# A change to a kernel

A Trainium2 kernel in raw Bass for eight cores. Each change is traced through the code before it is run; then its result is given, and at the end why.

## The inputs

From the reference program:

~~~python
D_MODEL = 1024
BATCH = 1
SEQ = 1024
DEPTH = 1
DEC_BATCH = 1
DEC_SEQ = 64
PAST_LEN = 1024
CHUNK = 64
HEAD_DIM = 64
N_HEADS = (D_MODEL // 2) // HEAD_DIM
ATT_DIM = N_HEADS * HEAD_DIM
CONV_DIM = D_MODEL // 2
CONV_W = 3
MIX_DIM = ATT_DIM + CONV_DIM
IN_DIM = 4 * ATT_DIM + N_HEADS + 4 * CONV_DIM
SPLIT_POINTS = (ATT_DIM, 2 * ATT_DIM, 3 * ATT_DIM, 4 * ATT_DIM, 4 * ATT_DIM + N_HEADS,
                4 * ATT_DIM + N_HEADS + CONV_DIM, 4 * ATT_DIM + N_HEADS + 2 * CONV_DIM,
                4 * ATT_DIM + N_HEADS + 3 * CONV_DIM)
Q_BLOCK = 128
ATTN_SCALE = HEAD_DIM ** -0.5
EPS = 1e-6
NEG = -1e30
kernel_name = "fox_shortconv_parallel_hybrid_step"
_drawn_inputs = setup_inputs
def setup_inputs(seed: int = 0) -> dict:
    key = jax.random.key(seed)
    ks = jax.random.split(key, 16)
    f32 = jnp.float32
    x_prompt = jax.random.normal(ks[0], (BATCH, SEQ, D_MODEL), f32)
    x_sample = jax.random.normal(ks[1], (DEC_BATCH, DEC_SEQ, D_MODEL), f32)
    cache_k = jax.random.normal(ks[2], (DEPTH, DEC_BATCH, PAST_LEN, N_HEADS, HEAD_DIM), f32)
    cache_v = jax.random.normal(ks[3], (DEPTH, DEC_BATCH, PAST_LEN, N_HEADS, HEAD_DIM), f32)
    cache_logf = jax.nn.log_sigmoid(3.0 + jax.random.normal(ks[4], (DEPTH, DEC_BATCH, PAST_LEN, N_HEADS), f32))
    state_conv = 0.5 * jax.random.normal(ks[5], (DEPTH, DEC_BATCH, CONV_W - 1, CONV_DIM), f32)
    norm_g = 1.0 + 0.01 * jax.random.normal(ks[6], (DEPTH, D_MODEL), f32)
    w_in = jax.random.normal(ks[7], (DEPTH, D_MODEL, IN_DIM), f32) * D_MODEL ** -0.5
    b_f = jax.random.uniform(ks[8], (DEPTH, N_HEADS), f32, minval=1.0, maxval=6.0)
    q_norm_g = 1.0 + 0.01 * jax.random.normal(ks[9], (DEPTH, HEAD_DIM), f32)
    k_norm_g = 1.0 + 0.01 * jax.random.normal(ks[10], (DEPTH, HEAD_DIM), f32)
    conv_w = jax.random.normal(ks[11], (DEPTH, CONV_W, CONV_DIM), f32) * CONV_W ** -0.5
    att_out_g = 1.0 + 0.01 * jax.random.normal(ks[12], (DEPTH, ATT_DIM), f32)
    conv_out_g = 1.0 + 0.01 * jax.random.normal(ks[13], (DEPTH, CONV_DIM), f32)
    w_out = jax.random.normal(ks[14], (DEPTH, MIX_DIM, D_MODEL), f32) * (0.5 * MIX_DIM ** -0.5)
    return {"x_prompt": x_prompt, "x_sample": x_sample, "cache_k": cache_k, "cache_v": cache_v,
            "cache_logf": cache_logf, "state_conv": state_conv, "norm_g": norm_g, "w_in": w_in,
            "b_f": b_f, "q_norm_g": q_norm_g, "k_norm_g": k_norm_g, "conv_w": conv_w,
            "att_out_g": att_out_g, "conv_out_g": conv_out_g, "w_out": w_out}
def setup_inputs(seed=0):
    import zlib
    import numpy as np
    out = dict(_drawn_inputs(seed))
    spreads = {}
    factors = {'cache_logf': 27.115,
     'state_conv': 9.285,
     'norm_g': 3.817,
     'q_norm_g': 8.0,
     'k_norm_g': 5.107,
     'att_out_g': 64.0,
     'conv_out_g': 64.0}
    for name, (base, spread) in spreads.items():
        noise = np.random.default_rng([zlib.crc32(name.encode()), seed]).standard_normal(out[name].shape)
        drawn = base * np.exp(spread * noise) if base else spread * noise
        out[name] = __import__('jax').numpy.asarray(drawn.astype(out[name].dtype))
    for name, factor in factors.items():
        out[name] = (out[name] * factor).astype(out[name].dtype)
    return out
~~~

## The kernel

This version passes the check below. Parts that the changes do not touch are left out, as marked.

~~~python
from contextlib import ExitStack
import concourse.bass as bass
from concourse import mybir
ALU = mybir.AluOpType
ACT = mybir.ActivationFunctionType
AX = mybir.AxisListType.X
F32 = mybir.dt.float32
F32R = mybir.dt.float32r
BF16 = mybir.dt.bfloat16
NCORES = 8
P = 128
DM = 1024
KD = DM // P
NH = 8
HD = 64
AD = NH * HD
CD = 512
CJ = CD // P
SEQ = 1024
NS = 64
QS = 10
PAST = 1024
PB = SEQ // P
OWN = PB - 1
NT = PB
NEW = PB
NB = 2 * PB + 1
EPS = 1e-6
HALO = 2
YC = P + QS
UC = P + HALO + QS
OC = HALO + UC
S0 = P
KVF = 2 * AD + NH
# ... lines 35 to 37 left out
V_C = AD - V_B
NOWN = 24
KINDS = [("q", j) for j in range(CJ)] + [(k, j) for j in range(CJ) for k in "ChB"] + [("g", j) for j in range(CJ)] + [
# ... lines 41 to 44 left out
for _name, _n in (("gx", KD), ("gq", 1), ("gk", 1), ("gk_row", HD), ("ga_g", CJ), ("gc_g", CJ), ("tap", CJ * 3), ("past", CJ * 2),
                  ("b_bc", NH), ("vis", NB), ("bias", NB)):
    SMALL[_name] = (sum(n for _, n in SMALL.values()), _n)
NSMALL = sum(n for _, n in SMALL.values())
TILES = list(range(PB))
XK = 2
W_FIRST = CHUNKS[0][1]
HALVES = [(slice(0, HD), slice(HD, P)), (slice(HD, P), slice(0, HD))]
WARM = 12
QUAD = 32
# ... lines 55 to 58 left out
def build(nc, x_tiles, x_rows, x_own, w_kvf, w_blocks, small, squares, masks, cached_kt, cached_v,
          cached_lf, y_t, k_own, v_own, lf_own, k_new, v_new, lf_new, last_u):
    ctx = ExitStack()
    with ctx:
        LIMIT = 229368
        def region(first, end=LIMIT):
            spot = [first]
            def put(name, shape, dt):
                size = 2 if dt == BF16 else 4
                for n in shape[1:]:
                    size *= n
                t = nc.alloc_sbuf_tensor_at(name, shape, dt, offset=spot[0])
                spot[0] += (size + 31) // 32 * 32
                assert spot[0] <= end, (name, spot[0], end)
                return t
            return put, spot
        put, spot = region(16512)
# ... lines 76 to 82 left out
        sel_s = put("sel_s", [P, P], F32R)
# ... lines 84 to 110 left out
        own_at = spot[0]
        scratch = put("scratch", [P, KD * OC], F32)
        own_sq = scratch[:, :].rearrange("p (k n) -> p k n", k=KD)
        q_f = scratch[:, 0:CJ * YC].rearrange("p (j n) -> p j n", j=CJ)
        q_sq = scratch[:, CJ * YC:2 * CJ * YC].rearrange("p (j n) -> p j n", j=CJ)
        gates, _ = region(own_at, spot[0])
        gc = gates("gc", [P, CJ, YC], F32)
        ga = gates("ga", [P, CJ, YC], F32)
        z_at = spot[0]
        z = put("z", [P, CJ, YC], F32)
        masks_f = region(z_at, spot[0])[0]("masks_f", [P, MASKS], F32)
        z_inv = put("z_inv", [P, YC], F32)
        conv_at = spot[0]
        z_sq = put("z_sq", [P, CJ, YC], F32)
        conv, _ = region(conv_at, spot[0])
# ... lines 126 to 128 left out
        a_sq = region(conv_at, spot[0])[0]("a_sq", [P, CJ, YC], F32)
        qp_hi = put("qp_hi", [P, NH, P], F32R)
        qp_lo = put("qp_lo", [P, NH, P], F32R)
        qs = put("qs", [P, CJ, QUAD], F32)
        kt = put("kt", [P, NH, SEQ], F32R)
        kt_new = put("kt_new", [P, CJ, NS], F32)
        v_at = spot[0]
        v_sb = put("v_sb", [P, NT, AD], F32)
        k_fresh = region(v_at + K_NEW_IN * AD * 4, v_at + PB * AD * 4)[0]("k_fresh", [NS, AD], F32)
        keys_at = spot[0]
        k_sq = put("k_sq", [P, AD], F32)
        kn = put("kn", [P, 2, AD], F32)
        keys_end = spot[0]
        w_raw = put("w_raw", [P, RAW, KVF], F32)
        ring_at = spot[0]
        ring = put("ring", [P, SLOTS - RAW, KD * P], F32)
        early, _ = region(ring_at + KD * P * 4, spot[0])
        xr1 = early("xr1", [P, KD * P], F32)
        xo = early("xo", [P, KD, OC], F32)
        first = spot[0]
        put, spot = region(first)
        x_at = first + 2 * KD * KVF * 4
        w_hi = put("w_hi", [P, KD, KVF], F32R)
        w_lo = put("w_lo", [P, KD, KVF], F32R)
        xh = put("xh", [P, 2, KD * 2 * P], F32R)
        xr0 = put("xr0", [P, KD * P], F32)
        xt = put("xt", [P, DM], F32)
# ... lines 156 to 162 stand in the diff
        before = put("before", [P, NB, NH], F32)
        neg_c = put("neg_c", [P, NB, NH], F32)
        neg_c2 = put("neg_c2", [P, NB, NH, 2], F32)
        p_s = put("p_s", [P, PAST + NS], F32)
        sums_end = spot[0]
        pt_s = put("pt_s", [P, PB + 1, P], F32)
        prob = put("prob", [P, 2, SEQ], F32)
        pt = put("pt", [P, 2, PB, 2, P], F32)
        assert spot[0] <= x_at + KD * 2 * P * 4
        o_s = put("o_s", [P, P], F32)
        att_t = put("att_t", [P, CJ, YC], F32)
        a_inv = put("a_inv", [P, YC], F32)
# ... lines 175 to 181 stand in the diff
        ps = ctx.enter_context(nc.psum_tensor("ps", [P, 8, 512], F32))
        sem = lambda name: ctx.enter_context(nc.semaphore(name))
        consts_loaded = sem("consts_loaded")
        small_loaded = sem("small_loaded")
        x_first_loaded = [sem("x_first_loaded_0"), sem("x_first_loaded_1")]
        x_loaded = [sem("x_loaded_0"), sem("x_loaded_1")]
        xt_loaded = sem("xt_loaded")
        xo_loaded = sem("xo_loaded")
        raw_loaded = [sem(f"raw_loaded_{i}") for i in range(RAW)]
        block_loaded = [sem(f"block_loaded_{i}") for i in range(SLOTS)]
        cache_k_loaded = [sem("cache_k_loaded_0"), sem("cache_k_loaded_1")]
# ... lines 193 to 198 stand in the diff
        u_stored = sem("u_stored")
        y_stored = sem("y_stored")
        consts_made = sem("consts_made")
        pads_made = sem("pads_made")
        dve_chain = sem("dve_chain")
        w_first_high = sem("w_first_high")
        w_first_low = sem("w_first_low")
        x_first_high = sem("x_first_high")
        x_first_low = sem("x_first_low")
        x_high_made = sem("x_high_made")
        x_low_made = sem("x_low_made")
        x_squared = sem("x_squared")
        x_rooted = sem("x_rooted")
        x_inverted = sem("x_inverted")
        w_high_made = sem("w_high_made")
# ... lines 214 to 222 left out
        kt_low_made = sem("kt_low_made")
# ... lines 224 to 233 left out
        q_squared = sem("q_squared")
        q_summed = sem("q_summed")
        q_rooted = sem("q_rooted")
        q_scaled = sem("q_scaled")
        q_high_made = sem("q_high_made")
        q_ready = sem("q_ready")
        u_kept = sem("u_kept")
        z_squared = sem("z_squared")
        z_summed = sem("z_summed")
        z_rooted = sem("z_rooted")
        z_normed = sem("z_normed")
        gates_made = sem("gates_made")
        z_gated = sem("z_gated")
        f_step = sem("f_step")
        lf_made = sem("lf_made")
# ... lines 249 to 254 stand in the diff
        c_taken_dve = sem("c_taken_dve")
        scored = sem("scored")
        max_made = sem("max_made")
        exp_made = sem("exp_made")
        p_scaled = sem("p_scaled")
        p_turned = sem("p_turned")
        p_taken_dve = sem("p_taken_dve")
        p_taken_act = sem("p_taken_act")
        sample_den_made = sem("sample_den_made")
        sample_p_taken = sem("sample_p_taken")
        sample_weighed = sem("sample_weighed")
        o_taken = sem("o_taken")
        o_turned = sem("o_turned")
        sample_put = sem("sample_put")
        weighed = sem("weighed")
# ... lines 270 to 295 left out
            return NOWN + OUT_ITEMS.index((branch, n // 2))
        def block_ready(b):
            return block_loaded[slot(b)], 16 * ((b + RAW) // SLOTS + (slot(b) >= RAW))
        def block_used(b):
            if b < NOWN:
                return block_made, b + 1
            branch, m = OUT_ITEMS[b - NOWN]
            return (out_z_made if branch == "z" else out_a_made), 2 * m + 2
        def own_cols(kind):
            return slice(0, OC) if kind in "Ch" else slice(HALO, HALO + YC)
        def score_bank(i):
            return 3 if i % 2 else 0
        Z_BANKS = [2, 2, 2, 2, 0, 1, 2, 3]
        A_BANKS = [0, 1, 2, 3, 4, 5, 0, 1]
        def x_view(p):
# ... lines 311 to 316 stand in the diff
            dve = C_GROUPS[g][3]
            return (c_taken_dve if dve else c_taken_act), sum(C_GROUPS[n][3] == dve for n in range(g + 1))
        program = ctx.enter_context(nc.Block())
        @program.sync
        def _(sp):
            def load_x(p):
                t = TILES[p]
                if p >= 2:
                    sp.wait_ge(x_low_made, p if p > 2 else 1)
                sp.dma_start(x_raw(p), x_tiles[t]).then_inc(x_loaded[p % 2], 16)
            def load_x_part(p, k0, k1, loaded):
                sp.dma_start(x_raw(p)[:, k0:k1, :], x_tiles[TILES[p]][:, k0:k1, :]).then_inc(loaded, 16)
            def load_xt(p):
                t = TILES[p]
                if p:
                    sp.wait_ge(x_squared, p)
                sp.dma_start(xt[:, :], x_rows[t * P:(t + 1) * P, :]).then_inc(xt_loaded, 16)
            def load_w(k):
                if k >= RAW:
                    sp.wait_ge(w_low_made, k - RAW + 1)
                sp.dma_start(w_raw[:, k % RAW, :], w_kvf[:, k, :]).then_inc(raw_loaded[k % RAW], 16)
            def load_block(b):
                i = slot(b)
                if b >= SLOTS:
                    sp.wait_ge(*block_used(b - SLOTS))
                elif i < RAW:
                    sp.wait_ge(w_low_made, KD)
                elif i == RAW + 1:
                    sp.wait_ge(x_low_made, 2)
# ... lines 346 to 351 stand in the diff
            load_x_part(1, 0, XK, x_first_loaded[1])
            load_w(1)
            load_x_part(0, XK, KD, x_loaded[0])
            load_w(2)
            load_x_part(1, XK, KD, x_loaded[1])
            load_w(3)
            sp.dma_start(xo[:, :, :], x_own).then_inc(xo_loaded, 16)
            load_w(4)
            sp.dma_start(squares_f[:, :], squares).then_inc(consts_loaded, 16)
            sp.dma_start(masks_f[:, :], masks).then_inc(consts_loaded, 16)
            load_w(5)
            load_xt(0)
            load_w(6)
            load_w(7)
            load_block(0)
# ... lines 367 to 380 left out
                if p == 3:
                    sp.wait_ge(k_gained, 1)
                    sp.dma_start(k_new, k_fresh[:, :]).then_inc(k_stored, 16)
                    sp.wait_ge(vf_taken, 1)
                    sp.dma_start(v_new, v_sb[0:NS, 0, :]).then_inc(v_stored, 16)
            for b in range(3 * LAST - 1, NOWN):
                load_block(b)
            sp.wait_ge(chunk_made, 3 * LAST)
            sp.wait_ge(x_low_made, NT)
            sp.wait_ge(x_squared, NT)
            for half in (1, 0):
                cols = slice(half * 512, (half + 1) * 512)
                sp.dma_start(ckt[:, :, cols], cached_kt[:, :, cols]).then_inc(cache_k_loaded[half], 16)
            for b in range(NOWN, NOWN + 2):
                load_block(b)
# ... lines 396 to 401 stand in the diff
            sp.dma_start(v_own, v_sb[:, OWN, :]).then_inc(v_stored, 16)
            load_block(NOWN + 3)
            sp.dma_start(y_out[:, :, :], x_own[:, :, HALO:HALO + YC]).then_inc(residual_loaded, 16)
            sp.wait_ge(u_kept, 2 * CJ)
            sp.dma_start(last_u, u_last[:, :, :]).then_inc(u_stored, 16)
# ... lines 407 to 412 stand in the diff
                sp.wait_ge(y_made, min(j + 2, NOUT - 1))
                if j + 2 == NOUT:
                    sp.wait_ge(y_last_made, 1)
                sp.dma_start(y_t[:, j:j + 2, :], y_out[:, j:j + 2, :]).then_inc(y_stored, 16)
            sp.wait_ge(k_stored, 32)
            sp.wait_ge(v_stored, 32)
            sp.wait_ge(lf_stored, 32)
            sp.wait_ge(u_stored, 16)
            sp.wait_ge(y_stored, 16 * NOUT // 2)
        @program.scalar
        def _(act):
            def x_high(p):
                act.wait_ge(x_loaded[p % 2], 16 * (p // 2 + 1))
                if p >= 2:
                    act.wait_ge(chunk_made, 3 * (p - 1))
# ... lines 428 to 452 left out
            def square_b(p):
# ... lines 454 to 456 left out
                act.activation(k_sq[:, K_A:AD], bank[:, 0:K_B], ACT.Square).then_inc(k_squared, 1)
# ... lines 458 to 461 left out
            def k_root(p):
# ... lines 463 to 465 left out
                act.activation(k_rms[:, t, :], k_ss[:, t, :], ACT.Sqrt, scale=1.0 / HD, bias=k_eps[:, t:t + 1]).then_inc(k_rooted, 1)
            def take_vf(p):
# ... lines 468 to 471 left out
                act.activation(v_sb[:, t, V_B:AD], bank[:, 0:V_C], ACT.Copy, scale=x_inv[:, t:t + 1])
                act.activation(fx[:, t, :], bank[:, V_C:V_C + NH], ACT.Copy, scale=x_inv[:, t:t + 1]).then_inc(vf_taken, 1)
            def kt_high(p):
# ... lines 475 to 479 left out
                for odd, (r, _) in enumerate(HALVES):
                    ins = act.copy(kt[r, odd:NH:2, t * P:(t + 1) * P], bank[r])
                ins.then_inc(kt_high_made, 1)
# ... lines 483 to 514 left out
            for p in range(2, LAST):
# ... lines 516 to 518 left out
                if p == 4:
                    act.wait_ge(q_summed, 2)
                    for n in range(2):
                        act.activation(q_sq[:, 2 * n:2 * n + 2, :], ps[:, 6 + n, 0:2 * YC].rearrange("p (j n) -> p j n", n=YC), ACT.Sqrt,
                                       scale=1.0 / HD, bias=eps_c[:, :]).then_inc(q_rooted, 1)
# ... lines 524 to 534 left out
                if p == 3:
                    act.wait_ge(block_taken, CJ)
                    act.activation(q_sq, q_f, ACT.Square).then_inc(q_squared, 1)
                if p == 5:
                    act.wait_ge(q_scaled, 1)
                    for odd, (r, other) in enumerate(HALVES):
                        for to in (r, other):
                            ins = act.copy(qp_hi[to, odd:NH:2, :], q_f[r, :, 0:P])
                    ins.then_inc(q_high_made, 1)
# ... lines 544 to 559 left out
            def take_c(g):
                s0, s1, bank, dve = C_GROUPS[g]
                if not dve:
                    act.wait_ge(c_turned, g + 1)
                    act.wait_ge(c_cleared, 1)
                    act.copy(neg_ct[0:2 * NH, s0 * P:s1 * P], ps[0:2 * NH, bank, 0:(s1 - s0) * P]).then_inc(c_taken_act, 1)
            def soft_sample():
                act.wait_ge(max_made, 1)
                act.activation(p_s[:, :], ps[:, S_BANK:S_BANK + 3, :].rearrange("p b n -> p (b n)")[:, 0:PAST + NS], ACT.Exp,
# ... lines 569 to 576 left out
            def p_second(i):
# ... lines 578 to 580 left out
                act.copy(pt[:, i // 2 % 2, CJ:PB, i % 2, :], ps[:, 6, :].rearrange("p (b n) -> p b n", n=P)).then_inc(p_taken_act, 1)
# ... lines 582 to 593 left out
            act.copy(pt_s[0:NS, NEW, :], ps[0:NS, 6, 0:P]).then_inc(p_taken_act, 1)
# ... lines 595 to 605 left out
                if i in (5, 7):
                    att_high(i // 2 - 2)
            p_second(NH - 1)
            att_high(2)
            act.activation(warm[:, :], eps_c[:, :], ACT.Sqrt)
            att_high(3)
            act.wait_ge(a_summed, 1)
            act.activation(a_inv[:, :], ps[:, 6, 0:YC], ACT.Sqrt, scale=1.0 / AD, bias=eps_c[:, :]).then_inc(a_rooted, 1)
        @program.gpsimd
        def _(pool):
            pool.memset(ones_f[:, :], 1.0).then_inc(pads_made, 1)
            pool.memset(qs[:, :, :], 0.0).then_inc(pads_made, 1)
            pool.memset(lf[:, NEW, :], 0.0).then_inc(pads_made, 1)
            pool.memset(head_ones[:, :], 0.0).then_inc(pads_made, 1)
            pool.memset(qp_lo[:, :, :].bitcast(F32), 0.0).then_inc(pads_made, 1)
            pool.wait_ge(pads_made, 5)
            pool.memset(head_ones[0:HD, 0:HD], 1.0).then_inc(pads_made, 1)
            pool.memset(head_ones[HD:P, HD:P], 1.0).then_inc(pads_made, 1)
            pool.wait_ge(pads_made, 7)
            pool.wait_ge(own_squared, 1)
            for n, half in enumerate((CJ, 2, 1)):
                if n:
                    pool.wait_ge(own_folded, n)
                pool.tensor_tensor(own_sq[:, 0:half, :], own_sq[:, 0:half, :], own_sq[:, half:2 * half, :], ALU.add).then_inc(own_folded, 1)
            def fold(squares, folded, ready):
                for j in range(1, CJ):
                    pool.wait_ge(ready, j + 1)
                    if j > 1:
                        pool.wait_ge(folded, j - 1)
                    pool.tensor_tensor(squares[:, 0, :], squares[:, 0, :], squares[:, j, :], ALU.add).then_inc(folded, 1)
            fold(z_sq, z_folded, z_squared)
            pool.wait_ge(chunk_made, 3 * NT)
            pool.memset(neg_ct[:, :].bitcast(F32), 0.0).then_inc(c_cleared, 1)
            fold(a_sq, a_folded, a_squared)
            for n in range(NOUT - 1):
                pool.wait_ge(out_z_put, n + 1)
                pool.wait_ge(y_normed, n + 1)
                pool.tensor_tensor(y_out[:, n, :], y_out[:, n, :], y_sum[:, n % 3, :], ALU.add).then_inc(y_made, 1)
        @program.vector
        def _(dve):
            done = [0]
            def link(ins):
                done[0] += 1
                ins.then_inc(dve_chain, 1)
                dve.wait_ge(dve_chain, done[0])
            def x_low(p):
                dve.wait_ge(x_high_made, p + 1)
                v = x_view(p)
                ks = slice(XK if p < 2 else 0, KD)
                dve.tensor_tensor(v[:, ks, 1, :], x_raw(p)[:, ks, :], v[:, ks, 0, :].bitcast(F32), ALU.subtract).then_inc(x_low_made, 1)
            def x_first(p):
                dve.wait_ge(x_first_high, p + 1)
                v = x_view(p)
                dve.tensor_tensor(v[:, 0:XK, 1, :], x_raw(p)[:, 0:XK, :], v[:, 0:XK, 0, :].bitcast(F32), ALU.subtract).then_inc(x_first_low, 1)
            def w_lower(k, c0=0, c1=KVF):
                high, low, n = (w_high_made, w_low_made, k + 1) if c1 == KVF else (w_first_high, w_first_low, 1)
                dve.wait_ge(high, n)
                dve.scalar_tensor_tensor(out=w_lo[:, k, c0:c1], in0=w_raw[:, k % RAW, c0:c1], scalar=gx[:, k:k + 1],
                                         in1=w_hi[:, k, c0:c1].bitcast(F32), op0=ALU.mult, op1=ALU.subtract).then_inc(low, 1)
# ... lines 665 to 673 left out
            def k_norm(p):
                t = TILES[p]
                heads = lambda a: a.rearrange("p (h d) -> p h d", d=HD)
# ... lines 677 to 680 left out
                na = K_A // HD
                for c, (h0, h1) in enumerate(((0, na), (na, NH))):
                    src = ps[:, chunk_bank(p, c), 0:(h1 - h0) * HD]
                    dve.tensor_tensor(heads(kn[:, p % 2, h0 * HD:h1 * HD]), heads(src),
                                      k_inv[:, t, h0:h1].unsqueeze(2).to_broadcast([P, h1 - h0, HD]), ALU.mult).then_inc(k_taken, 1)
                if t in (0, OWN):
# ... lines 687 to 689 left out
                    dve.tensor_tensor(heads(out[:, :]), heads(kn[0:r, p % 2, :]),
                                      gk_row[0:r, :].unsqueeze(1).to_broadcast([r, NH, HD]), ALU.mult).then_inc(k_gained, 1)
            def kt_low(p):
# ... lines 693 to 695 left out
                cols = slice(t * P, (t + 1) * P)
                for odd, (r, other) in enumerate(HALVES):
                    ins = dve.tensor_tensor(kt[other, odd:NH:2, cols], bank[r], kt[r, odd:NH:2, cols].bitcast(F32), ALU.subtract)
                ins.then_inc(kt_low_made, 1)
            def take_block(b):
                kind, j = KINDS[b]
                cols = own_cols(kind)
                got = ps[:, own_bank(b), 0:cols.stop - cols.start]
                dve.wait_ge(block_made, b + 1)
                if kind in "qag":
                    to = {"q": q_f, "a": ga, "g": gc}[kind]
# ... lines 707 to 710 left out
                if kind == "h":
                    for to, c0, n in ((0, 0, HALO + P), (HALO + P, HALO + YC, HALO), (UC - QS + HALO, HALO + P, QS)):
                        ins = dve.tensor_tensor(u_sb[:, to:to + n], got[:, c0:c0 + n], c_sb[:, c0:c0 + n], ALU.mult)
                    ins.then_inc(block_taken, 1)
                    dve.wait_ge(block_taken, b + 1)
                    s = slice(HALO + P, HALO + P + HALO)
# ... lines 717 to 723 left out
                if kind == "B":
                    dve.tensor_tensor(z[:, j, 0:P], got[:, 0:P], y_cv[:, 0:P], ALU.mult)
                    dve.tensor_tensor(z[:, j, S0:YC], got[:, S0:YC], y_cv[:, UC - QS:UC], ALU.mult).then_inc(block_taken, 1)
                    dve.wait_ge(block_taken, b + 1)
            def own_norm(k0, k1):
                for k in range(k0, k1):
                    ins = dve.scalar_tensor_tensor(out=ho[:, k, :], in0=xo[:, k, :], scalar=gx[:, k:k + 1], in1=r_own[:, :],
                                                   op0=ALU.mult, op1=ALU.mult)
                if k1 == KD:
                    ins.then_inc(own_normed, 1)
            def q_norm():
                dve.wait_ge(pads_made, 3)
                dve.wait_ge(q_rooted, 2)
                link(dve.reciprocal(q_sq, q_sq))
                link(dve.tensor_tensor(q_f, q_f, q_sq, ALU.mult))
                for j in range(CJ):
                    for half in range(2):
                        r = slice(half * HD, (half + 1) * HD)
                        ins = dve.tensor_scalar(qs[r, j, half * QS:(half + 1) * QS], q_f[r, j, S0:YC], gq_new[r, :], None, ALU.mult)
                ins.then_inc(q_ready, 1)
                dve.tensor_scalar(q_f[:, :, 0:P], q_f[:, :, 0:P], gq_prompt[:, :], None, ALU.mult).then_inc(q_scaled, 1)
# ... lines 745 to 755 left out
            link(dve.tensor_scalar(gq_new[:, :], gq[:, :], HD ** -0.5, None, ALU.mult))
# ... lines 757 to 771 left out
            dve.tensor_copy(sel_s[:, :], masks_f[:, P + NS:MASKS]).then_inc(consts_made, 1)
# ... lines 773 to 775 left out
            k_sum(1)
            k_norm(1)
            take_block(0)
            take_block(1)
            tok(2)
            for p in range(2, LAST):
                b = OWN_AT[p][0]
                if p == 2:
                    kt_low(0)
                    take_block(b)
                    x_low(3)
                    k_sum(p)
                    take_block(b + 1)
                    kt_low(1)
                else:
                    x_low(p + 1)
                    if p == 6:
# ... lines 793 to 800 stand in the diff
                    k_sum(p)
                    take_block(b + 1)
                k_norm(p)
                tok(p + 1)
                if p == 4:
                    q_norm()
                take_block(b + 2)
            dve.wait_ge(vf_taken, NT)
            link(dve.tensor_tensor(fx[:, :, :], fx[:, :, :], b_bc[:, :].unsqueeze(1).to_broadcast([P, NT, NH]), ALU.add))
            link(dve.tensor_scalar(f2[:, :, :], fx[:, :, :], -1.0, None, ALU.mult))
            dve.tensor_tensor(f1[:, :, :], fx[:, :, :], f2[:, :, :], ALU.min).then_inc(f_step, 1)
            take_block(17)
            kt_low(LAST - 1)
            dve.wait_ge(z_rooted, 1)
            link(dve.reciprocal(z_inv[:, :], z_inv[:, :]))
            dve.tensor_tensor(z[:, :, :], z[:, :, :], z_inv[:, :].unsqueeze(1).to_broadcast([P, CJ, YC]), ALU.mult).then_inc(z_normed, 1)
# ... lines 817 to 821 left out
            link(dve.tensor_tensor(f4[:, :, :], f2[:, :, :], f4[:, :, :], ALU.subtract))
            link(dve.tensor_tensor(f4[:, :, :], f4[:, :, :], f1[:, :, :], ALU.mult))
            link(dve.tensor_tensor(f3[:, :, :], f3[:, :, :], f4[:, :, :], ALU.add))
            dve.wait_ge(pads_made, 3)
            dve.scalar_tensor_tensor(out=lf[:, 0:PB, :], in0=fx[:, 0:PB, :], scalar=0.0, in1=f3[:, 0:PB, :], op0=ALU.min, op1=ALU.subtract)
            dve.scalar_tensor_tensor(out=lf[0:NS, NEW, :], in0=fx[0:NS, 0, :], scalar=0.0, in1=f3[0:NS, 0, :], op0=ALU.min,
                                     op1=ALU.subtract).then_inc(lf_made, 1)
# ... lines 829 to 831 left out
            dve.wait_ge(sums_made, 2)
            n = NB * NH
            link(dve.tensor_tensor(total[:, :, :], ps[:, 7, n:2 * n].rearrange("p (b h) -> p b h", h=NH),
                                   vis[:, :].unsqueeze(2).to_broadcast([P, NB, NH]), ALU.mult))
            link(dve.memset(before[:, 0:NEW + 2:NEW + 1, :], 0.0))
            for b in range(1, PB):
                link(dve.tensor_tensor(before[:, b:b + NEW + 2:NEW + 1, :], before[:, b - 1:b + NEW + 1:NEW + 1, :],
                                       total[:, b - 1:b + NEW + 1:NEW + 1, :], ALU.add))
            take_block(20)
            link(dve.tensor_tensor(before[:, NEW, :], before[:, NB - 1, :], total[:, NB - 1, :], ALU.add))
            link(dve.tensor_tensor(before[:, :, :], before[:, :, :], bias[:, :].unsqueeze(2).to_broadcast([P, NB, NH]), ALU.subtract))
            link(dve.scalar_tensor_tensor(out=neg_c[:, :, :], in0=ps[:, 7, 0:n].rearrange("p (b h) -> p b h", h=NH), scalar=-1.0,
                                          in1=before[:, :, :], op0=ALU.mult, op1=ALU.subtract))
            link(dve.tensor_copy(neg_c2[:, :, :, 0].bitcast(F32R), neg_c[:, :, :]))
            dve.tensor_tensor(neg_c2[:, :, :, 1], neg_c[:, :, :], neg_c2[:, :, :, 0], ALU.subtract).then_inc(neg_c_made, 1)
# ... lines 847 to 854 stand in the diff
            def take_c(g):
                s0, s1, bank, by_dve = C_GROUPS[g]
                if by_dve:
                    dve.wait_ge(c_turned, g + 1)
                    dve.wait_ge(c_cleared, 1)
                    dve.tensor_copy(neg_ct[0:2 * NH, s0 * P:s1 * P], ps[0:2 * NH, bank, 0:(s1 - s0) * P]).then_inc(c_taken_dve, 1)
            def top_sample():
                dve.wait_ge(scored, 1)
                dve.tensor_reduce(neg_max[:, NH:NH + 1], ps[:, S_BANK:S_BANK + 3, :].rearrange("p b n -> p (b n)")[:, 0:PAST + NS], AX,
                                  ALU.max, negate=True).then_inc(max_made, 1)
            def top(i):
                dve.wait_ge(scored, i + 2)
                s = score_bank(i)
                dve.tensor_reduce(neg_max[:, i:i + 1], ps[:, s:s + 2, :].rearrange("p b n -> p (b n)"), AX,
                                  ALU.max, negate=True).then_inc(max_made, 1)
# ... lines 870 to 895 left out
            for half, bank in enumerate((2, 7)):
                dve.tensor_copy(pt_s[:, CJ * half:CJ * half + CJ, :], ps[:, bank, :].rearrange("p (b n) -> p b n", n=P)).then_inc(
# ... lines 898 to 901 left out
            for i in range(2, NH):
                scale_p(i - 1)
                top(i)
                if i == 3:
                    dve.wait_ge(o_turned, 1)
                    for half in range(2):
                        r = slice(half * HD, (half + 1) * HD)
                        src = ps[r, 2, P:2 * P].rearrange("p (j n) -> p j n", n=QUAD)
                        ins = dve.tensor_copy(att_t[r, :, S0:YC], src[:, :, half * QS:(half + 1) * QS])
                    ins.then_inc(sample_put, 1)
                    dve.wait_ge(gates_made, 2)
                    dve.wait_ge(z_normed, 1)
                    for j in range(CJ):
                        ins = dve.scalar_tensor_tensor(out=z[:, j, :], in0=z[:, j, :], scalar=gc_g[:, j:j + 1], in1=gc[:, j, :],
                                                       op0=ALU.mult, op1=ALU.mult)
                    ins.then_inc(z_gated, 1)
# ... lines 918 to 946 left out
        def _(pe):
            def product(out, a_hi, a_lo, b_hi_, b_lo_, first, last):
                pe.matmul(out, a_hi, b_hi_, start=first, stop=False)
                pe.matmul(out, a_hi, b_lo_, start=False, stop=False)
                return pe.matmul(out, a_lo, b_hi_, start=False, stop=last)
            def chunk(p, c, k):
                c0, c1 = CHUNKS[c]
                x = x_view(p)
                w = slice(c0, c1)
# ... lines 956 to 966 left out
            def turn_k(p):
# ... lines 968 to 970 left out
                else:
                    pe.wait_ge(kt_low_made, p)
# ... lines 973 to 976 left out
            def own_block(b):
                w = block(b).rearrange("p (k n) -> p k n", k=KD)
                cols = own_cols(KINDS[b][0])
                out = ps[:, own_bank(b), 0:cols.stop - cols.start]
                pe.wait_ge(*block_ready(b))
                for k in range(KD):
                    m = pe.matmul(out, w[:, k, :], ho[:, k, cols], start=k == 0, stop=k == KD - 1)
# ... lines 984 to 992 left out
            pe.wait_ge(pads_made, 1)
# ... lines 994 to 1005 left out
                    for c in range(3):
                        if k == 0 and p == 0 and c == 1:
                            pe.wait_ge(w_low_made, 1)
                        m = chunk(p, c, k)
                        if k == KD - 1:
                            m.then_inc(chunk_made, 1)
                if k == 3:
                    pe.wait_ge(own_folded, 3)
                    pe.matmul(ps[:, 6, 0:OC], ones_f[:, :], own_sq[:, 0, :], start=True, stop=True).then_inc(own_summed, 1)
            own(0)
            own(1)
            for p in range(2, LAST):
                b = OWN_AT[p][0]
                pe.wait_ge(x_low_made, p + 1)
                chunk_whole(p, 0)
                own(b)
                if p == 4:
                    pe.wait_ge(q_squared, 1)
                    pe.wait_ge(pads_made, 7)
                    for n in range(2):
                        pe.matmul(ps[:, 6 + n, 0:2 * YC], head_ones[:, :], q_sq[:, 2 * n:2 * n + 2, :].rearrange("p j n -> p (j n)"),
                                  start=True, stop=True).then_inc(q_summed, 1)
                turn_k(0 if p == 2 else p - 1)
                chunk_whole(p, 1)
                own(b + 1)
                if p == 2:
                    turn_k(1)
                chunk_whole(p, 2)
                own(b + 2)
            pe.wait_ge(x_low_made, NT)
            chunk_whole(LAST, 2)
            own(17)
            turn_k(LAST - 1)
            pe.wait_ge(z_folded, CJ - 1)
            pe.matmul(ps[:, 7, 0:YC], ones_f[:, :], z_sq[:, 0, :], start=True, stop=True).then_inc(z_summed, 1)
            chunk_whole(LAST, 0)
            own(18)
# ... lines 1043 to 1053 left out
            own(22)
            own(23)
            def turn_c(g):
                s0, s1, bank, _ = C_GROUPS[g]
                for s in range(s0, s1):
                    m = pe.transpose(ps[0:2 * NH, bank, (s - s0) * P:(s - s0 + 1) * P],
                                     neg_c2[:, s, :, :].rearrange("p h n -> p (h n)"), ident)
                m.then_inc(c_turned, 1)
            pe.wait_ge(neg_c_made, 1)
            pe.wait_ge(q_ready, 1)
            pe.wait_ge(vf_taken, NT)
            pe.wait_ge(k_taken, 2 * NT)
            for g in range(3):
                turn_c(g)
            pe.wait_ge(kt_low_made, PB)
# ... lines 1069 to 1076 stand in the diff
            def score_sample():
                for g in (0, 1, 2):
                    pe.wait_ge(*c_taken(g))
                for half in range(2):
                    c0 = (NEW + 1) * P + half * 512
                    pe.matmul(ps[:, S_BANK + half, :], sel_s[:, :], neg_ct[:, c0:c0 + 512], start=False, stop=True, skip_group_check=True)
                out = ps[:, S_BANK + 2, 0:NS]
                for j in range(CJ):
                    pe.matmul(ps[j * QUAD:(j + 1) * QUAD, S_BANK + 2, 0:NS], qs[:, j, :], kt_new[:, j, :], start=True, stop=True)
                pe.matmul(out, sel_s[:, :], neg_ct[:, NEW * P:NEW * P + NS], start=False, stop=False, skip_group_check=True)
                pe.matmul(out, ident_b[:, :], mask_s_b[:, :], start=False, stop=True, skip_group_check=True).then_inc(scored, 1)
            def score(i):
                if i == 0:
                    pe.wait_ge(sel_made, 1)
                    pe.wait_ge(q_ready, 2)
                    pe.wait_ge(kt_low_made, PB)
                    pe.wait_ge(*c_taken(3))
                    pe.wait_ge(*c_taken(4))
                elif i == 1:
# ... lines 1096 to 1107 stand in the diff
                pe.wait_ge(p_scaled, i + 1)
                for g in range(2):
                    if g:
                        pe.wait_ge(p_taken_act, i + 1)
                    elif i:
                        pe.wait_ge(p_taken_dve, i)
                    for n in range(CJ):
                        b = CJ * g + n
                        m = pe.transpose(ps[:, 5 + g, n * P:(n + 1) * P], prob[:, i % 2, b * P:(b + 1) * P], ident)
                    m.then_inc(p_turned, 1)
            def turn_sample():
                pe.wait_ge(exp_made, 1)
                for b in range(PB):
                    m = pe.transpose(ps[:, 2 if b < CJ else 7, b % CJ * P:(b % CJ + 1) * P], p_s[:, b * P:(b + 1) * P], ident)
                m.then_inc(p_turned, 1)
                pe.transpose(ps[0:NS, 6, 0:P], p_s[:, PAST:PAST + NS], ident).then_inc(p_turned, 1)
            def weigh_sample(part):
                pe.wait_ge(sample_p_taken, part + 1)
                if part == 0:
                    pe.wait_ge(cache_v_loaded, 16)
# ... lines 1128 to 1134 stand in the diff
                        rows_j = slice(j * QUAD, (j + 1) * QUAD)
                        m = pe.matmul(ps[rows_j, 2, 0:P], pt_s[0:NS, NEW, rows_j], v_sb[0:NS, 0, j * P:(j + 1) * P], start=False, stop=True)
                    m.then_inc(sample_weighed, 1)
            def weigh(p, part):
                if part == 0:
                    pe.wait_ge(p_taken_dve, 2 * p + 2)
                    if p >= 2:
                        pe.wait_ge(att_put, p - 1)
                else:
                    pe.wait_ge(p_taken_act, 2 * p + 3)
                cols = slice(p % 2 * P, (p % 2 + 1) * P)
                for b in range(CJ * part, CJ * part + CJ):
                    for n, (r, _) in enumerate(HALVES):
                        m = pe.matmul(ps[r, 7, cols], v_sb[:, b, p * P + n * HD:p * P + (n + 1) * HD], pt[:, p % 2, b, n, :],
                                      start=b == 0, stop=b == PB - 1)
# ... lines 1150 to 1224 left out
_OUTS = [("y_t", (P, NOUT, YC)), ("k_own", (P, AD)), ("v_own", (P, AD)), ("lf_own", (P, NH)), ("k_new", (NS, AD)),
         ("v_new", (NS, AD)), ("lf_new", (NS, NH)), ("last_u", (P, CJ, 4))]
def kernel(**inputs):
# ... lines 1228 to 1232 left out
    f0 = 4 * AD
    col = {"q": 0, "a": 3 * AD, "B": f0 + NH, "C": f0 + NH + CD, "h": f0 + NH + 2 * CD, "g": f0 + NH + 3 * CD}
# ... lines 1235 to 1240 left out
    for branch, m in OUT_ITEMS:
        rows = slice(CJ, KD) if branch == "z" else slice(0, CJ)
        blocks.append(np.concatenate([outs[2 * m][:, rows], outs[2 * m + 1][:, rows]], axis=1))
    q, z32 = np.arange(P), np.float32(0)
    hidden = np.float32(-1e30)
    shared = {
        "w_kvf": by_row_block(np.concatenate([w[:, AD:3 * AD], w[:, f0:f0 + NH]], axis=1)),
        "w_blocks": np.stack(blocks).reshape(NOWN + NOUT, P, KD * P),
        "cached_kt": a["cache_k"][0, 0].reshape(PAST, CJ, P).transpose(2, 1, 0),
        "cached_v": a["cache_v"][0, 0].reshape(PB, P, AD).transpose(1, 0, 2),
        "cached_lf": a["cache_logf"][0, 0].reshape(PB, P, NH).transpose(1, 0, 2),
        "squares": np.concatenate([np.eye(P, dtype=np.float32), (q[:, None] <= q[None, :]).astype(np.float32)], axis=1),
    }
    gains = {
        "gx": a["norm_g"][0].reshape(KD, P).T, "gq": np.tile(a["q_norm_g"][0], 2)[:, None], "gk": np.tile(a["k_norm_g"][0], 2)[:, None],
        "gk_row": np.broadcast_to(a["k_norm_g"], (P, HD)), "ga_g": by_channel(a["att_out_g"])[:, :, 0],
# ... lines 1257 to 1261 left out
    row_used = row % QUAD < 2 * QS
    row_head = row // QUAD * 2 + row % QUAD // QS
# ... lines 1264 to 1268 left out
    for c in range(NCORES):
        tile_0 = x[0:P] if c == last_core else fresh
        order = [b for b in range(PB - 1) if b != c][c == last_core:] + [c]
        tiles = [tile_0] + [x[b * P:(b + 1) * P] for b in order]
        q0 = min(c * QS, NS - QS)
        own_x = np.zeros((OC, DM), np.float32)
        own_x[HALO:HALO + P] = x[c * P:(c + 1) * P]
        own_x[HALO + P:HALO + YC] = xs[q0:q0 + QS]
# ... lines 1277 to 1282 left out
        seen = np.array([c == last_core] + [b <= c for b in order] + [True] * (NB - PB))
# ... lines 1284 to 1288 left out
        after = np.arange(NS)[None, :] > q0 + row[:, None] % QUAD % QS
# ... lines 1290 to 1303 left out
    heads = lambda m: m.reshape(1, 1, -1, NH, HD)
    y_new = np.concatenate([m[S0:] for m in y[0:last_core - 1]] + [y[last_core - 1][S0 + (last_core * QS - NS):]])
    return (np.concatenate([m[0:P] for m in y])[None], y_new[None],
            heads(np.concatenate(get("k_own"))), heads(np.concatenate(get("v_own"))),
            np.concatenate(get("lf_own")).reshape(1, 1, SEQ, NH), last[0:2].reshape(1, 1, 2, CD),
            heads(get("k_new")[0]), heads(get("v_new")[0]), get("lf_new")[0].reshape(1, 1, NS, NH), last[2:4].reshape(1, 1, 2, CD))
~~~

## The check

Each version is built for the chip and then run in the instruction-level simulator with its race detector on. The run must end, and the outputs must be finite and agree with the reference within bounds. A version can fail by a data race, a semaphore race, a deadlock, NaN or inf, wrong values, a read of memory that it has not written, or a refusal by the build. The simulator fills memory that was never written with NaN and refuses most reads of bytes that still belong to an earlier tile.

## Change 1, to the kernel above

~~~diff
--- before.py
+++ after.py
@@ -156,7 +156,7 @@
         k_out = k_sq
         put, spot = region(first)
         cv = put("cv", [P, PB, AD], F32)
-        sel = put("sel", [P, NH, P], F32R)
+        sel = put("sel", [P, 2, P], F32R)
         neg_ct = put("neg_ct", [P, NB * P], F32R)
         sums_at = spot[0]
         total = put("total", [P, NB, NH], F32)
@@ -175,7 +175,10 @@
         att_g = put("att_g", [P, CJ, YC], F32)
         assert spot[0] <= x_at + KD * 2 * P * 4
         put, spot = region(x_at + KD * 2 * P * 4)
+        ckt_at = spot[0]
         ckt = put("ckt", [P, CJ, PAST], F32)
+        kd_a = region(ckt_at, spot[0])[0]("kd_a", [P, 4, SEQ], F32R)
+        kd_b = region(first, first + PB * AD * 4)[0]("kd_b", [P, 2, SEQ], F32R)
         y_out = put("y_out", [P, NOUT, YC], F32)
         put, _ = region(sums_at, sums_end)
         y_sum = put("y_sum", [P, 3, YC], F32)
@@ -193,6 +196,7 @@
         cache_v_loaded = sem("cache_v_loaded")
         cache_lf_loaded = sem("cache_lf_loaded")
         residual_loaded = sem("residual_loaded")
+        kd_loaded = [sem(f"kd_loaded_{i}") for i in range(1, NH // 2)]
         k_stored = sem("k_stored")
         v_stored = sem("v_stored")
         lf_stored = sem("lf_stored")
@@ -249,6 +253,8 @@
         sums_made = sem("sums_made")
         neg_c_made = sem("neg_c_made")
         sel_made = sem("sel_made")
+        cache_scored = sem("cache_scored")
+        cache_weighed = sem("cache_weighed")
         c_turned = sem("c_turned")
         c_cleared = sem("c_cleared")
         c_taken_act = sem("c_taken_act")
@@ -311,6 +317,8 @@
             return xh[:, 1 - p % 2, :].rearrange("p (k s n) -> p k s n", s=2, n=P)
         def x_raw(p):
             return (xr1 if p == 1 else xr0)[:, :].rearrange("p (k n) -> p k n", n=P)
+        def kd(i):
+            return kd_a[:, i - 2, :] if i < 6 else kd_b[:, i - 6, :]
         C_GROUPS = [(8, 12, 0, False), (12, 16, 1, True), (16, 17, 2, False), (0, 4, 0, True), (4, 8, 1, True)]
         S_BANK = 5
         def c_taken(g):
@@ -346,6 +354,11 @@
                 elif i > RAW + 1:
                     sp.wait_ge(own_normed, 1)
                 sp.dma_start(block(b), w_blocks[b]).then_inc(block_loaded[i], 16)
+            def load_kd(p):
+                for odd, (r, other) in enumerate(HALVES):
+                    i = 2 * p + odd
+                    sp.dma_start(kd(i)[r, :].bitcast(F32), kt[r, i, :].bitcast(F32)).then_inc(kd_loaded[p - 1], 16)
+                    sp.dma_start(kd(i)[other, :].bitcast(F32), neg_ct[0:HD, 0:SEQ].bitcast(F32)).then_inc(kd_loaded[p - 1], 16)
             sp.dma_start(small_f[:, :], small).then_inc(small_loaded, 16)
             load_w(0)
             load_x_part(0, 0, XK, x_first_loaded[0])
@@ -396,6 +409,13 @@
             sp.wait_ge(chunk_made, 3 * NT)
             sp.dma_start(cv[:, :, :], cached_v).then_inc(cache_v_loaded, 16)
             load_block(NOWN + 2)
+            sp.wait_ge(cache_scored, 2)
+            sp.wait_ge(kt_low_made, PB)
+            sp.wait_ge(*c_taken(3))
+            sp.wait_ge(*c_taken(4))
+            sp.wait_ge(c_cleared, 1)
+            load_kd(1)
+            load_kd(2)
             sp.wait_ge(k_gained, 2)
             sp.dma_start(k_own, k_out[:, :]).then_inc(k_stored, 16)
             sp.wait_ge(vf_taken, NT)
@@ -407,6 +427,8 @@
             sp.wait_ge(lf_made, 1)
             sp.dma_start(lf_own, lf[:, OWN, :]).then_inc(lf_stored, 16)
             sp.dma_start(lf_new, lf[0:NS, NEW, :]).then_inc(lf_stored, 16)
+            sp.wait_ge(cache_weighed, 2)
+            load_kd(3)
             for b in range(NOWN + 4, NOWN + NOUT):
                 load_block(b)
             for j in range(0, NOUT, 2):
@@ -793,8 +815,10 @@
                         dve.wait_ge(q_high_made, 1)
                         dve.wait_ge(pads_made, 7)
                         for odd, (r, _) in enumerate(HALVES):
-                            ins = dve.tensor_tensor(qp_lo[r, odd:NH:2, :], q_f[r, :, 0:P], qp_hi[r, odd:NH:2, :].bitcast(F32),
-                                                    ALU.subtract)
+                            dve.tensor_tensor(qp_lo[r, odd:NH:2, :], q_f[r, :, 0:P], qp_hi[r, odd:NH:2, :].bitcast(F32), ALU.subtract)
+                        for odd, (_, other) in enumerate(HALVES):
+                            first_of = sel_s[0:HD, QUAD + odd * QS:P:QUAD].bitcast(F32)
+                            ins = dve.tensor_copy(qp_lo[other, 2 + odd:NH:2, :], first_of.unsqueeze(2).to_broadcast([HD, CJ - 1, P]))
                         ins.then_inc(q_ready, 1)
                     take_block(b)
                     kt_low(p - 1)
@@ -847,8 +871,8 @@
             take_block(21)
             kt_low(LAST)
             for half in range(2):
-                first_of = sel_s[:, half * QS:P:QUAD].bitcast(F32)
-                ins = dve.tensor_copy(sel[:, half:NH:2, :], first_of.unsqueeze(2).to_broadcast([P, CJ, P]))
+                first_of = sel_s[:, half * QS:half * QS + 1].bitcast(F32)
+                ins = dve.tensor_copy(sel[:, half, :], first_of.to_broadcast([P, P]))
             ins.then_inc(sel_made, 1)
             take_block(22)
             take_block(23)
@@ -1069,8 +1093,9 @@
             for half in (1, 0):
                 pe.wait_ge(cache_k_loaded[half], 16)
                 for j in range(CJ):
-                    pe.matmul(ps[j * QUAD:(j + 1) * QUAD, S_BANK + half, :], qs[:, j, :], ckt[:, j, half * 512:(half + 1) * 512],
-                              start=True, stop=True)
+                    m = pe.matmul(ps[j * QUAD:(j + 1) * QUAD, S_BANK + half, :], qs[:, j, :], ckt[:, j, half * 512:(half + 1) * 512],
+                                  start=True, stop=True)
+                m.then_inc(cache_scored, 1)
             for g in (3, 4):
                 pe.wait_ge(*c_taken(g - 3))
                 turn_c(g)
@@ -1096,12 +1121,16 @@
                     pe.wait_ge(block_taken, NOWN)
                 else:
                     pe.wait_ge(exp_made, i)
+                    pe.wait_ge(kd_loaded[i // 2 - 1], 64)
                 for half in range(2):
                     out = ps[:, score_bank(i) + half, :]
                     cols = slice(half * 512, (half + 1) * 512)
                     pe.matmul(out, qp_hi[:, i, :], kt[:, i, cols], start=True, stop=False)
-                    pe.matmul(out, qp_lo[:, i, :], kt[:, i, cols], start=False, stop=False)
-                    m = pe.matmul(out, sel[:, i, :], neg_ct[:, cols], start=False, stop=half == 0)
+                    if i < 2:
+                        pe.matmul(out, qp_lo[:, i, :], kt[:, i, cols], start=False, stop=False)
+                        pe.matmul(out, sel[:, i, :], neg_ct[:, cols], start=False, stop=half == 0)
+                    else:
+                        pe.matmul(out, qp_lo[:, i, :], kd(i)[:, cols], start=False, stop=half == 0)
                 m = pe.matmul(out[:, 512 - P:512], ident_b[:, :], future_b[:, :], start=False, stop=True)
                 m.then_inc(scored, 1)
             def turn_p(i):
@@ -1128,7 +1157,8 @@
                 for b in range(CJ * part, CJ * part + CJ):
                     for j in range(CJ):
                         rows_j = slice(j * QUAD, (j + 1) * QUAD)
-                        pe.matmul(ps[rows_j, 2, 0:P], pt_s[:, b, rows_j], cv[:, b, j * P:(j + 1) * P], start=b == 0, stop=False)
+                        m = pe.matmul(ps[rows_j, 2, 0:P], pt_s[:, b, rows_j], cv[:, b, j * P:(j + 1) * P], start=b == 0, stop=False)
+                m.then_inc(cache_weighed, 1)
                 if part:
                     pe.wait_ge(p_taken_act, 1)
                     for j in range(CJ):
~~~

### Trace

1. The hunks in order.
   - `sel` shrinks from [P, 8, P] to [P, 2, P]; later tiles of that region move down.
   - `kd_a` [P, 4, 1024] is laid over `ckt`, and `kd_b` [P, 2, 1024] over the start of `cv`.
   - New semaphores: `kd_loaded` (3), `cache_scored`, `cache_weighed`.
   - `kd(i)` selects a plane; `load_kd(p)` issues four DMAs.
   - The SP queue gains five waits and `load_kd(1)`, `load_kd(2)` before the `k_own` store, and `cache_weighed` plus `load_kd(3)` before blocks NOWN+4 on.
   - DVE at `p == 6` writes selectors into `qp_lo[other]` for heads 2 to 7; the `sel` copies now make two planes.
   - PE increments `cache_scored` per half and `cache_weighed` per part; `score` waits on `kd_loaded` and folds two products into one for `i >= 2`.

2. Space. `sel` loses 4096 − 1024 = 3072 bytes. Relative to `first`: `cv` 0..16384, `sel` ..17408, `neg_ct` (17·128·4 = 8704) ..26112, the sums group (544·3 + 1088 + 4352 = 7072) ..33184, `pt_s` ..37792, `prob` ..45984, `pt` ..62368, `o_s` ..62880, `att_t` ..65088, `a_inv` (padded to 576) ..65664, `att_g` ..67872. The bound is 66048 + 8192 = 74240. `kd_a` is 4·1024·4 = 16384, exactly the size of `ckt`. `kd_b` is 8192 inside the 16384 of `cv`. Everything fits, and `y_out` keeps its address.

3. Do the moved tiles meet a live earlier tile? They lie over `w_hi`, `w_lo` and, for the end of `att_g`, `xh` plane 0. `neg_ct` is cleared after `pool.wait_ge(chunk_made, 3 * NT)`. `total` follows `sums_made`, whose matmuls use log-forget values from all tiles; the final `w` chunk precedes `own(18)` in PE order. `sel` is written after `take_block(21)`. The rest is later, so the `w` and `xh` bytes are retired.

4. Algebra for head i = 2p + odd with (r, other). `kt[r]` holds high k, `kt[other]` low k; `qp_hi` holds high q in both halves. So `qp_hi × kt` gives q_hi·(k_hi + k_lo). Formerly `qp_lo` was q_lo on r and zero on other. Now `kd[r]` = k_hi and `kd[other]` = `neg_ct[0:64]`, with a selector in `qp_lo[other]`: q_lo·k_hi plus the decay row. Are all decay rows within 64? `take_c` writes `neg_ct[0:2 * NH]`, 16 rows, and the rest is memset to zero, so nothing is cut off.

5. Selector indices. `sel_s[0:HD, QUAD + odd * QS:P:QUAD]` gives columns 32, 64, 96 for odd = 0 and 42, 74, 106 for odd = 1. With `row_head = row // QUAD * 2 + row % QUAD // QS` these are heads 2, 4, 6 and 3, 5, 7, matching `2 + odd:NH:2`. Shapes are [64, 3, 128] on both sides. For heads 0 and 1, columns 0 and 10 feed `sel[:, 0]` and `sel[:, 1]`, and `qp_lo[other]` stays zero there, so the old three-product path still holds.

6. Does `qp_lo[other]` race with the Pool memset, or with the write of `sel_s`? The memset is covered by `pool.wait_ge(pads_made, 5)` ahead of the increments to 7, and DVE waits `pads_made, 7`. `sel_s` is written by DVE early; `q_norm` at p = 4 runs `link(...)`, which waits on a later DVE completion, and the Trainium skill calls the VectorE queue strict FIFO. The copy has one SBUF input, so the two-quadrant rule is not met; moving from partitions 0..63 to 64..127 resembles the existing `kt_low` writes. `q_ready` still reaches 2, on the last copy.

7. Sources of `load_kd`. `kt_low_made` = 8 covers `kt[r]`, since the low subtraction reads the high values of every tile. For `neg_ct[0:64, 0:1024]`, columns belong to groups 3 and 4: `c_taken(3)` is (`c_taken_dve`, 2), `c_taken(4)` is (`c_taken_dve`, 3), and `c_cleared` covers rows 16..63. No later writer of these bytes is printed. Both sides are bitcast to F32, so these SP transfers do not cast, which the skill reserves for GpSimd.

8. Destinations. `kd_a` overwrites `ckt`: the two increments of `cache_scored` sit on the last matmul of each half, and matmuls complete in program order, so 2 means all `ckt` reads and, through `cache_k_loaded`, both loads are over. `kd_b` covers `cv` blocks 0..3, read in part 0; `cache_weighed` = 2 comes after both parts. `m` is rebound for the `v_sb` matmuls, so `sample_weighed` keeps its own carrier.

9. Counts. Each `load_kd` adds 4·16 = 64 to its own semaphore. `score(2)` and `score(3)` wait `kd_loaded[0]`, 4 and 5 index 1, 6 and 7 index 2, each at the full 64. An intermediate value cannot satisfy the wait.

10. Could SP now stall the work it waits for? Cache scoring and groups 3 and 4 need loads issued earlier (`ckt`, blocks to 23, the masks); the `cached_lf` load is in lines left out, and no later load of it appears among the printed SP lines. Output blocks need `z_gated` or attention results, and DVE reaches `z_gated` only after `o_turned`, which follows the sample weighing. Delaying blocks NOWN+3 and NOWN+4 therefore blocks nothing upstream.

11. `score(6)` and `load_kd(3)`: `score(6)` waits `exp_made, 6`, the sample plus heads 0 to 4. Head 4 needs `top(4)`, after DVE passes `o_turned` at i = 3, so sample weighing is already complete by then. The PE loop itself is left out, but this dependency excludes a cycle on `kd_loaded[2]`.

12. Delayed stores. `k_out` is `k_sq`, with no printed writer after `k_gained` 2; `v_sb`, `lf` and `u_last` show no overwrite among the printed lines either. The `y_out` residual comes before `y_made` work through its own semaphore.

13. Score accumulation. For i ≥ 2, half 0 stops on the `kd` product, and half 1 stays open until the mask matmul. The first product starts each bank, and the bank choice is unchanged. Zeros multiply only finite values, so −1e30 in another head's row gives no NaN.

14. Build legality: are F32R matmul operands written by a F32 DMA accepted? The bits copied are already F32R values, and F32 memsets already write into `qp_lo` and `neg_ct`. The Trainium skill does not say whether a builder checks the producer; this stays a residual risk.

15. Forecast: a pass. The riskiest new access is the DMA into `kd_b` over `cv`, closed by `sp.wait_ge(cache_weighed, 2)`; the folded product agrees with the old sum. The remaining doubt is a builder rule about the DMA-written F32R operand.

Verdict before the run: it passes the check (chance of passing: 80 in 100).

### Result

The version passed the check. It also gave the right result on a Trainium2 chip.

## Why change 1 passed

A near version read memory that it had not written, or went out of bounds:

~~~text
RuntimeError: Attempt to read data for sbuf tensor kd_a_125 (id: 82) accessed memory that's potentially conflicting with
  - ckt_124 (line 70, 
~~~

From that version to this one:

~~~diff
--- before.py
+++ after.py
@@ -359,5 +359,5 @@
                     i = 2 * p + odd
                     sp.dma_start(kd(i)[r, :].bitcast(F32), kt[r, i, :].bitcast(F32)).then_inc(kd_loaded[p - 1], 16)
-                    sp.dma_start(kd(i)[other.start:other.start + 2, :].bitcast(F32), neg_ct[2 * i:2 * i + 2, 0:SEQ].bitcast(F32)).then_inc(kd_loaded[p - 1], 16)
+                    sp.dma_start(kd(i)[other, :].bitcast(F32), neg_ct[0:HD, 0:SEQ].bitcast(F32)).then_inc(kd_loaded[p - 1], 16)
             sp.dma_start(small_f[:, :], small).then_inc(small_loaded, 16)
             load_w(0)
@@ -414,4 +414,5 @@
             sp.wait_ge(*c_taken(3))
             sp.wait_ge(*c_taken(4))
+            sp.wait_ge(c_cleared, 1)
             load_kd(1)
             load_kd(2)
@@ -643,8 +644,5 @@
             pool.memset(head_ones[0:HD, 0:HD], 1.0).then_inc(pads_made, 1)
             pool.memset(head_ones[HD:P, HD:P], 1.0).then_inc(pads_made, 1)
-            for odd, (_, other) in enumerate(HALVES):
-                rows = slice(other.start, other.start + 2)
-                pool.memset(qp_lo[rows, 2 + odd:NH:2, :].bitcast(F32), 1.0).then_inc(pads_made, 1)
-            pool.wait_ge(pads_made, 9)
+            pool.wait_ge(pads_made, 7)
             pool.wait_ge(own_squared, 1)
             for n, half in enumerate((CJ, 2, 1)):
@@ -816,8 +814,10 @@
                     if p == 6:
                         dve.wait_ge(q_high_made, 1)
-                        dve.wait_ge(pads_made, 9)
+                        dve.wait_ge(pads_made, 7)
                         for odd, (r, _) in enumerate(HALVES):
-                            ins = dve.tensor_tensor(qp_lo[r, odd:NH:2, :], q_f[r, :, 0:P], qp_hi[r, odd:NH:2, :].bitcast(F32),
-                                                    ALU.subtract)
+                            dve.tensor_tensor(qp_lo[r, odd:NH:2, :], q_f[r, :, 0:P], qp_hi[r, odd:NH:2, :].bitcast(F32), ALU.subtract)
+                        for odd, (_, other) in enumerate(HALVES):
+                            first_of = sel_s[0:HD, QUAD + odd * QS:P:QUAD].bitcast(F32)
+                            ins = dve.tensor_copy(qp_lo[other, 2 + odd:NH:2, :], first_of.unsqueeze(2).to_broadcast([HD, CJ - 1, P]))
                         ins.then_inc(q_ready, 1)
                     take_block(b)
@@ -1046,5 +1046,5 @@
                 if p == 4:
                     pe.wait_ge(q_squared, 1)
-                    pe.wait_ge(pads_made, 9)
+                    pe.wait_ge(pads_made, 7)
                     for n in range(2):
                         pe.matmul(ps[:, 6 + n, 0:2 * YC], head_ones[:, :], q_sq[:, 2 * n:2 * n + 2, :].rearrange("p j n -> p (j n)"),
~~~

The change could most easily break at `pe.matmul(out, qp_lo[:, i, :], kd(i)[:, cols], start=False, stop=half == 0)`. It reads all 128 partitions of a plane laid over `ckt` (heads 2 to 5) or `cv` (heads 6 and 7).

`load_kd` writes both halves: 64 rows from `kt[r, i, :]` and 64 from `neg_ct[0:HD, 0:SEQ]` into `kd(i)[other, :]`. No row keeps old bytes. Of those 64, `take_c` fills 16 and the `neg_ct` memset zeroes the rest; `sp.wait_ge(c_cleared, 1)` orders it directly. The selector in `qp_lo[other]` picks the head's two decay rows.

The near version wrote `kd(i)[other.start:other.start + 2, :]`: two rows, so 66 of 128. The other 62 still belonged to `ckt`. The message names `kd_a` and `ckt`; the reading instruction is not printed but is likely the first score matmul with a `kd_a` plane.

The deciding rule is the check's own: most reads of bytes that still belong to an earlier tile are refused, as this read of `kd_a` was. On a chip the near version's leftover rows would meet zero weights in `qp_lo` and finite cached keys (`ckt`) or values (`cv`), so harm looks unlikely there (not run).

The trace in hindsight. The forecast was right. Steps 4 and 7 decided it: all 64 `other` rows come from `neg_ct`, whose unused rows are cleared. The trace never asked whether a plane could be left part-filled, and step 15 put the main risk at `cv` instead.

Step 3 is false in "the final `w` chunk precedes `own(18)`". Before `own(18)` the printed lines for the last tile show only `chunk_whole(LAST, 2)` and `chunk_whole(LAST, 0)`; chunk 1 of that tile is not among them. The clear of `neg_ct` is still safe through `pool.wait_ge(chunk_made, 3 * NT)`. For `total`, which also lies over `w_hi`, the order after that chunk rests on lines left out and on the clean run.

Steps 5, 10 and 11 rest partly on left-out lines: the mask contents, the `cached_lf` load and the PE loop. The pass settles step 14's doubt about F32R operands written by DMA, and the cycle doubts.

To carry over. When a matmul operand is assembled by DMA in a tile laid over an older one, check that the writes cover every partition and column the matmul reads, even rows that meet a zero weight.
